# A change to a kernel

A Trainium2 kernel in raw Bass. Each change is traced through the code before it is run; then its result is given, and at the end why.

## The inputs

From the reference program:

~~~python
D_MODEL = 1024
BATCH = 1
SEQ = 256
DEPTH = 2
D_MIX = D_MODEL
SSD_INNER = D_MIX // 2
SSD_HEAD_DIM = 64
SSD_HEADS = SSD_INNER // SSD_HEAD_DIM
SSD_GROUPS = 2
SSD_STATE = 128
SSD_CONV = 4
SSD_CHUNK = 128
SSD_XBC = SSD_INNER + 2 * SSD_GROUPS * SSD_STATE
POOL_WIDTH = D_MIX // 4
POOL_GROUPS = 4
POOL_GROUP_DIM = POOL_WIDTH // POOL_GROUPS
ATTN_WIDTH = D_MIX - SSD_INNER - POOL_WIDTH
ATTN_HEAD_DIM = 64
ATTN_HEADS = ATTN_WIDTH // ATTN_HEAD_DIM
ROPE_DIM = ATTN_HEAD_DIM // 4
ROPE_THETA = 500000.0
MOBA_BLOCK = 256
MOBA_TOPK = 3
MOBA_QCHUNK = 64
D_FF = 2816
RMS_EPS = 1e-6
OFF_Z = 0
OFF_XBC = OFF_Z + SSD_INNER
OFF_DT = OFF_XBC + SSD_XBC
OFF_POOL = OFF_DT + SSD_HEADS
OFF_Q = OFF_POOL + POOL_WIDTH
OFF_K = OFF_Q + ATTN_WIDTH
OFF_V = OFF_K + ATTN_WIDTH
IN_COLS = OFF_V + ATTN_WIDTH
GRID_W = 64
CTX_LEN = 256
HEAD_DIM = 64
N_HEADS_A = 8
N_KV_A = 2
N_HEADS_B = 8
N_KV_B = 2
G_A = N_HEADS_A // N_KV_A
G_B = N_HEADS_B // N_KV_B
QA = N_HEADS_A * HEAD_DIM
def setup_inputs(seed=0):
    out = dict(first_inputs(seed))
    for name, value in second_inputs(seed + 1).items():
        if name != "x":
            out[name + "_2"] = value
    return out
def setup_inputs(seed=0):
    import zlib
    import numpy as np
    out = dict(_drawn_inputs(seed))
    spreads = {}
    factors = {'conv_b': 4.274,
     'ctx_2': 6.201,
     'ada_b_2': 4.182,
     'norm1_g_2': 3.318,
     'norm2_g_2': 3.616,
     'qnorm_a_2': 8.0,
     'knorm_a_2': 8.0,
     'qnorm_b_2': 8.0,
     'knorm_b_2': 8.0,
     'sink_b_2': 8.0}
    for name, (base, spread) in spreads.items():
        noise = np.random.default_rng([zlib.crc32(name.encode()), seed]).standard_normal(out[name].shape)
        drawn = base * np.exp(spread * noise) if base else spread * noise
        out[name] = jnp.asarray(drawn.astype(out[name].dtype))
    for name, factor in factors.items():
        out[name] = (out[name] * factor).astype(out[name].dtype)
    return out
~~~

## The kernel

This version passes the check below. Parts that the changes do not touch are left out, as marked.

~~~python
from contextlib import ExitStack, contextmanager
import numpy as np
import concourse.bass as bass
from concourse import mybir
F32 = mybir.dt.float32
F32R = mybir.dt.float32r
ACT = mybir.ActivationFunctionType
ALU = mybir.AluOpType
AX = mybir.AxisListType.X
P = 128
S = 256
NT = S // P
D = 1024
KD = D // P
DEPTH = 2
# ... lines 16 to 18 left out
FC = 256
FB = FC // P
N1 = F1 // FC
NX = FE // FC
NM = NE * NX
GC = 512
PIECE = 2048
EPS = 1e-6
# ... lines 27 to 32 left out
TALL = NE - len(CAPS)
MID = TALL - 1
NWIDE = MID
SLOTS = sum(CAPS)
OFFS = tuple(sum(CAPS[:i]) for i in range(len(CAPS)))
LAST = NE - 1
# ... lines 39 to 103 left out
        for turn, label in self.loops:
# ... lines 105 to 109 left out
    def loop(self, engine, label, turns, start=0):
        before = dict(self.count)
# ... lines 112 to 121 left out
    of = {"W": iter([(r, j) for r in range(NWIDE) for j in range(NX)]), "M": iter([(MID, j) for j in range(NX)]),
          "N": iter([(r, j) for r in range(TALL, LAST) for j in range(NX)]), "L": iter([(LAST, j) for j in range(NX)])}
# ... lines 124 to 140 left out
HOME = [n % 3 if n < FIRST else (n - FIRST + 3) % RAWS for n in range(len(PIECES))]
# ... lines 142 to 147 left out
def build(nc, T, out, mods, kept):
    ctx = ExitStack()
    with ctx:
# ... lines 151 to 158 left out
        sem = Sems()
# ... lines 160 to 163 left out
        x_hi, x_lo = sb("x_hi", [P, KD, S], F32R), sb("x_lo", [P, KD, S], F32R)
        ht_hi, ht_lo = sb("ht_hi", [P, FB, S], F32R), sb("ht_lo", [P, FB, S], F32R)
        res = sb("res", [P, NT, D])
        xn = sb("xn", [P, NT, D])
        gbc = sb("gbc", [P, D])
        gcol = sb("gcol", [P, 4, KD])
        sg = sb("sg", [P, NT, FC])
        hb = sb("hb", [P, NT, FC])
        st = sb("st", [P, 2, NT])
        sums = sb("sums", [P, 2, NT, 2])
        xscale = sb("xscale", [P, NT])
        ident = sb("ident", [P, P])
# ... lines 176 to 181 left out
        mod = sb("mod", [P, KD, S])
# ... lines 183 to 188 left out
        def over(name, at, shape, dt=F32):
# ... lines 190 to 204 left out
        psum = ctx.enter_context(nc.psum_tensor("psum", [P, 8, 512], F32))
        Y = psum[:, 0:4, :].rearrange("p (t h) n -> p t (h n)", t=NT)
        TB, MB = psum[:, 6, :], psum[:, 7, :]
        def f(ap):
            return ap.bitcast(F32)
# ... lines 210 to 289 left out
        before, count_to = rpart(0, P), rpart(P, P)
# ... lines 291 to 306 left out
        BH = P // 2
# ... lines 308 to 330 left out
        def turned_x(t, k):
            return psum[:, XT[t][k // 2], (k % 2) * P:(k % 2) * P + P]
# ... lines 333 to 339 left out
        def _(sp):
# ... lines 341 to 383 left out
                    sp.wait_ge(sem["res_ready"], seen("res_ready", ada[2] * 2 * NT))
# ... lines 385 to 400 left out
            def layer(l):
                W = {k: T[k][l] for k in ("ff1_w_gate", "ff1_w_up", "ff1_w_down", "w_in", "w_out",
# ... lines 403 to 476 left out
        def _(pool):
            seen = Seen()
            seen.count["ada_row"] = 2
            M = mods
# ... lines 481 to 516 left out
            def link(ins):
                ins.then_inc(sem["pool_step"], 1)
                pool.wait_ge(sem["pool_step"], seen("pool_step"))
            def gains_in():
                pool.wait_ge(sem["x_lo"], seen("x_lo", KD))
# ... lines 522 to 527 left out
                pool.wait_ge(sem["res_ready"], seen("res_ready", 2 * NT))
                pool.sem_inc(sem["past_wait"], 1)
                pool.dma_start(gbc[:], bc(src)).then_inc(sem["gain_row"], 16)
            def pool_branch(l):
                W = T["pool_w"][l]
# ... lines 533 to 604 left out
            for n in range(2):
                pool.wait_ge(sem["a_done"], UNITS + n + 1)
                for j in range(2):
                    pool.wait_ge(sem[f"raw{j}"], 16 * (UNITS + DEPTH + 2 + n))
# ... lines 609 to 621 left out
        def _(pe):
            seen = Seen()
            seen.count.update({"raw0": 16, "raw1": 16, "split0": 1, "split1": 1, "split2": 1, "x_lo": 8, "ada_acc0": 1, "ada_acc1": 1})
            pe.sem_inc(sem["a_done"], 2)
            pe.sem_inc(sem["d_done"], 1)
            par = [0]
            def mm3(o, xh, xl, wh, wl, start, last):
                pe.matmul(o, xh, wh, start=start, stop=False, skip_group_check=True)
                pe.matmul(o, xh, wl, start=False, stop=False, skip_group_check=True)
                return pe.matmul(o, xl, wh, start=False, stop=last, skip_group_check=True)
            def keep_busy(bank, n):
                for _ in range(n):
                    pe.matmul(bank[:, 0:P], ident[:], ident[:], start=True, stop=True)
            def split_in():
                for j in range(2):
                    pe.wait_ge(sem[f"split{j}"], seen(f"split{j}"))
            def wview(n):
                b = par[0]
                return [w[:, b, :, 0:4 * n].rearrange("p j (k n) -> p j k n", n=n) for w in (a_hi, a_lo)]
            fresh = [0]
            def x_in(k):
                if fresh[0] and (fresh[0] == 1 or k % 2 == 0):
# ... lines 644 to 657 stand in the diff
                    arrived = ("x_lo0", "x_lo")[t]
                    for k in range(KD):
                        pe.wait_ge(sem[arrived], seen(arrived))
                        wh, wl = (w[:, b, :, k * FC:(k + 1) * FC] for w in (a_hi, a_lo))
# ... lines 662 to 669 stand in the diff
            def plain_tok(outs, n, c0=0, w=None, last=True, rows=False, between=None, held=None):
                w = w or n
                wh, wl = held or [[v[:, j] for j in range(2)] for v in wview(n)]
                for t in range(NT):
                    for k in range(KD):
                        x_in(k)
                        if between and t and k == 5:
                            between(0)
                        ins = mm3(outs[t], x_hi[:, k, t * P:(t + 1) * P], x_lo[:, k, t * P:(t + 1) * P],
                                  wh[k // 4][:, k % 4, c0:c0 + w], wl[k // 4][:, k % 4, c0:c0 + w],
                                  k == 0, k == KD - 1)
                    if rows and t == 0:
                        ins.then_inc(sem["y0"], 1)
                if last:
                    ins.then_inc(sem["a_done"], 1)
                    par[0] ^= 0 if held else 1
            def plain_tr(outs, n, last=True):
                wh, wl = wview(n)
# ... lines 688 to 695 left out
                if last:
                    ins.then_inc(sem["a_done"], 1)
# ... lines 698 to 700 left out
            def gate_up():
                split_in()
                b = par[0]
                for t in range(NT):
                    for k in range(KD):
                        x_in(k)
                        wh, wl = (w[:, b, :, k * FC:(k + 1) * FC] for w in (a_hi, a_lo))
# ... lines 708 to 710 left out
                    ins.then_inc(sem["a_done"] if t else sem["gu0"], 1)
                par[0] ^= 1
            def down_half(t, h, weights_hi, weights_lo, hidden_hi, hidden_lo, first, last):
                for b in range(FB):
                    wh, wl = (w[:, b * D + h * 512:b * D + h * 512 + 512] for w in (weights_hi, weights_lo))
# ... lines 716 to 727 left out
                ins.then_inc(sem["d_done"], 1)
            def last_downs(by_tiles):
# ... lines 730 to 741 left out
                down_tile(0, w2_hi, w2_lo, ht2_hi, ht2_lo, False, True).then_inc(sem["y0"], 1)
                down_half(1, 0, d_hi, d_lo, ht_hi, ht_lo, False, False)
                pe.wait_ge(sem["ht"], seen("ht"))
                down_half(1, 0, w2_hi, w2_lo, ht2_hi, ht2_lo, False, True).then_inc(sem["y0"], 1)
                down_half(1, 1, d_hi, d_lo, ht_hi, ht_lo, False, False).then_inc(sem["d_done"], 1)
                if by_tiles:
                    turn_rows(0)
                down_half(1, 1, w2_hi, w2_lo, ht2_hi, ht2_lo, False, True).then_inc(sem["d_done"], 1)
            def first_gate_up():
                for half in range(2):
                    pe.wait_ge(sem[f"split{half}"], seen(f"split{half}"))
                    for t in range(NT):
                        for k in range(4 * half, 4 * half + 4):
                            if t == 0:
                                x_in(k)
                            wh, wl = (w[:, 0, :, k * FC:(k + 1) * FC] for w in (a_hi, a_lo))
# ... lines 758 to 760 left out
                        if half:
                            ins.then_inc(sem["a_done"] if t else sem["gu0"], 1)
                par[0] ^= 1
            def turn_hidden():
                for t in range(NT):
                    pe.wait_ge(sem[f"h{t}"], seen(f"h{t}"))
                    for b in range(FB):
                        ins = pe.transpose(TB[:, b * S + t * P:b * S + (t + 1) * P], hb[:, t, b * P:(b + 1) * P], ident[:])
                ins.then_inc(sem["t_psum"], 1)
            def column_sum(q):
                pe.wait_ge(sem[f"ada_acc{q}"], seen(f"ada_acc{q}"))
                for g in range(4):
# ... lines 773 to 783 stand in the diff
                gate_up(); down(True)
                if ada:
                    column_sum(0)
                turn_hidden()
                with seen.loop(pe, label, (n - 3) // 2 - ada):
                    for q in range(2):
                        gate_up(); down(False)
                        if ada:
                            column_sum(1 - q)
                        turn_hidden()
                if ada:
                    gate_up(); down(False); column_sum(1); turn_hidden()
                    gate_up(); down(False); turn_hidden()
                for _ in range((n - 3) % 2):
                    gate_up(); down(False); turn_hidden()
                gate_up()
                last_downs(next_by_tiles)
# ... lines 801 to 827 left out
            def moe_gather():
# ... lines 829 to 831 left out
                for r in range(TALL, NE):
                    i = r - TALL
                    _, at = tall(r)
                    for t in range(NT):
                        of = twice[:, t].rearrange("p a n -> p (a n)") if r == LAST else onehot[t][:, at]
                        b, o = (6 + i // 2, (i % 2) * S) if i < 4 else (3, 0)
                        ins = pe.transpose(psum[0:summed(r), b, o + t * P:o + (t + 1) * P], of, ident[:])
                for r in range(TALL, NE):
                    rows, at = tall(r)
# ... lines 841 to 850 left out
            def moe_gate_up(c):
# ... lines 852 to 858 left out
                rows, at = (P, None) if r < TALL or r == LAST else tall(r)
                for t in range(2 if r < TALL else 1):
                    if t and c:
                        pe.wait_ge(sem["m_ht"], c)
                    for k in range(KD):
# ... lines 864 to 867 left out
                        wh, wl = (w[:, c % 2, :, k * FC:(k + 1) * FC] for w in (a_hi, a_lo))
                        o = psum[0:rows, banks_of(c)[t], :].rearrange("p (a n) -> p a n", n=FC)
                        if r == LAST or r == MID and t:
                            both = (x_both if r == LAST else b2)[:, k, :]
# ... lines 872 to 882 left out
            def moe_down(c):
# ... lines 884 to 891 left out
                for t in range(2 if r < TALL else 1):
                    for h in range(2):
                        for b in range(FB):
                            wh, wl = (w[c % 2][:, b * D + h * 512:b * D + h * 512 + 512] for w in (down_hi, down_lo))
# ... lines 896 to 966 left out
            def to_x(busy=0, after=5, step=1):
                keep_busy(TB, busy)
                for t in range(NT):
                    pe.wait_ge(sem["xn_ready"], seen("xn_ready"))
                    for k in range(KD):
                        if t and k == KD // 2:
                            pe.wait_ge(sem["xn_ready"], seen("xn_ready"))
                        ins = pe.transpose(psum[:, k // 2, (k % 2) * S + t * P:(k % 2) * S + (t + 1) * P],
                                           xn[:, t, k * P:(k + 1) * P], ident[:])
                        if t and k % 2:
                            ins.then_inc(sem["xt_psum"], 1)
                keep_busy(TB, after)
                fresh[0] = step
            def event(name):
                pe.wait_ge(sem[name], seen(name))
            def mixer():
# ... lines 983 to 996 left out
                def z_tile(t):
                    wh, wl = wview(GC)
# ... lines 999 to 1002 left out
                        ins.then_inc(sem["a_done"], 1)
# ... lines 1004 to 1107 left out
            for l in range(DEPTH):
                if l == 0:
                    to_x(after=18)
                    seen("res_ready", 2 * NT)
                ffn("pe_ff1", N1, True, l == 0, l > 0)
# ... lines 1113 to 1124 stand in the diff
                split_in(); plain_tok([psum[:, b + t, 0:256] for t in range(NT)], 256)
            event("heads_out"); event("heads_out")
            event("roped2")
            for y in range(2):
                for g in range(4):
# ... lines 1130 to 1166 left out
            for p in range(PAIRS):
# ... lines 1168 to 1173 left out
                for v in range(2):
# ... lines 1175 to 1177 left out
                    for j in range(4):
                        ins = pe.transpose(psum[:, 4 + v, j * P:(j + 1) * P], prob2[p % 2][:, v, j * P:(j + 1) * P], ident[:])
                    ins.then_inc(sem["pT2_psum"], 1)
            pe.wait_ge(sem["pT2"], 2 * PAIRS)
            values(PAIRS - 2)
# ... lines 1183 to 1189 stand in the diff
                    event("conv_free")
                split_in(); plain_tr(halves((b, b + 1)), GC)
            fresh[0] = 1
            for c in range(2):
                split_in(); plain_tok([psum[:, 2 * t + c, :] for t in range(NT)], GC, rows=c == 1)
            to_x(14)
            split_in(); plain_tr([TB[0:NE, 0:S]], NE)
# ... lines 1197 to 1202 left out
        def _(act):
            seen = Seen()
            seen.count.update({"a_done": 2, "y_done": 1, "raw0": 16, "raw1": 16})
            par = [0]
            def go(*a, **k):
                return nc.scalar.activation(*a, **k)
            def link(ins):
                ins.then_inc(sem["act_step"], 1)
                act.wait_ge(sem["act_step"], seen("act_step"))
            def event(name):
                act.wait_ge(sem[name], seen(name))
            def unit():
                act.wait_ge(sem["a_done"], seen("a_done"))
            def unit_skip():
                seen("a_done")
            def split_piece(j, n=PIECE, early=0):
                if j == 0:
                    act.wait_ge(sem["a_done"], seen("a_free") - early)
                act.wait_ge(sem[f"raw{j}"], seen(f"raw{j}", 16))
                go(a_hi[:, par[0], j, 0:n], raw[:, j, 0:n], ACT.Copy).then_inc(sem["hi"], 1)
                par[0] ^= j
# ... lines 1224 to 1233 left out
                act.wait_ge(sem["d_done"], seen("d_free"))
# ... lines 1235 to 1256 left out
            def ffn(label, n, nxt, split=False, scaled=False, by_tiles=False):
                period(0, None if split else PIECE, scaled=scaled)
                with seen.loop(act, label, (n - 2) // 2):
                    for _ in range(2):
                        period(1, PIECE, scaled=scaled)
                if n % 2:
                    period(1, PIECE, scaled=scaled)
                period(1, nxt, True, scaled=scaled)
                table(ACT.Sqrt)
                for t in range(NT):
                    at = slice(t * P, (t + 1) * P)
                    event("t_psum")
                    go(ht2_hi[:, :, at], TB.rearrange("p (b s) -> p b s", s=S)[:, :, at], ACT.Copy).then_inc(sem["ht_hi"], 1)
                    if t == 0 and not by_tiles:
                        split_piece(0)
            def table(func):
                c = 1 + (ACT.Sqrt, ACT.Silu, ACT.Exp).index(func)
                go(warm[:, c:c + 1], warm[:, 0:1], func)
            def root(t, width, double):
                go(st[:, 1, t:t + 1], st[:, 0, t:t + 1], ACT.Sqrt, scale=(4.0 if double else 1.0) / width,
                   bias=epsc[:, 1:2] if double else epsc[:, 0:1]).then_inc(sem["root"], 1)
            squared = mod[:].rearrange("p k s -> p (k s)")
            def pre_norm(src=lambda t: res[:, t, :], wait=lambda t: event("res_ready"), tiles=range(NT)):
# ... lines 1280 to 1284 left out
            def squares(src, of, t, h, mean_of, done):
                at = slice(h * GC, (h + 1) * GC)
# ... lines 1287 to 1290 left out
                go(st[:, 1, t:t + 1], sums[:, of, t, 1:2], ACT.Sqrt, bias=sums[:, of, t, 0:1]).then_inc(sem["root"], 1)
            def passage(wait, mean_of=None, piece=False):
                for t in range(NT):
                    if mean_of:
                        for h in range(2):
                            wait(t, h)
                            squares(Y[:, t, :], 1, t, h, mean_of, "squared")
                        sums_root(1, t, "squared")
                    if t == 0:
                        if piece:
                            split_piece(1)
                        event("res_ready")
                        pre_norm(tiles=(0,))
                    else:
                        for h in range(2):
                            event("res_ready")
                            squares(res[:, 1, :], 0, 1, h, D, "squared")
                        sums_root(0, 1, "squared")
            def rows_done(t, h):
# ... lines 1310 to 1315 left out
            def ffn_done(n):
                def wait(t, h):
                    if t == 0 and h == 0:
                        event("y0")
                    elif t and h == 0:
                        event("y0")
                    elif t:
                        act.wait_ge(sem["d_done"], seen("y_done", n))
                return wait
            def to_x(shifted=True):
                event("scale")
                for k in range(KD):
                    if k % 2 == 0:
                        event("xt_psum")
                    both = dict(bias=gcol[:, 1, k:k + 1], scale=gcol[:, 3, k:k + 1])
                    ins = go(x_hi[:, k, :], psum[:, k // 2, (k % 2) * S:(k % 2) * S + S], ACT.Identity, **both)
# ... lines 1332 to 1347 stand in the diff
                    for t in range(NT):
                        squares(Y[:, t, :], 1, t, 0, mean_of, "squared")
                    event("y0")
                else:
                    event("y0")
                    squares(Y[:, 0, :], 1, 0, 0, mean_of, "squared")
                squares(Y[:, 0, :], 1, 0, 1, mean_of, "squared")
                y_root(0, 3 if of_mixer else 2)
# ... lines 1356 to 1361 left out
                wait()
# ... lines 1363 to 1366 left out
                for t in range(NT):
                    event("res_ready"); event("res_ready")
                    go(squared[:, t * D:(t + 1) * D], res[:, t, :], ACT.Square, accum_out=st[:, 0, t:t + 1]).then_inc(sem["act_step"], 1)
# ... lines 1370 to 1372 left out
                go(xscale[:], st[:, 0, :], ACT.Sqrt, scale=1.0 / D, bias=epsc[:, 0:1]).then_inc(sem["root"], 1)
                table(ACT.Silu)
                event("xscale")
            def mixer():
# ... lines 1377 to 1429 left out
                go(xn[:, :, 512:768], MB.rearrange("p (t n) -> p t n", t=NT), ACT.Copy).then_inc(sem["pool_out"], 1)
# ... lines 1431 to 1447 left out
            for l in range(DEPTH):
                if l == 0:
# ... lines 1450 to 1452 left out
                    to_x(False)
                    split_half(1)
                act.wait_ge(sem["consts_in"], 1)
                go(cs[:].rearrange("p k r -> p r k"), small[:, 128:144].rearrange("p (r k) -> p r k", k=KD), ACT.Silu).then_inc(sem["silu_c"], 1)
                ffn("act_ff1", N1, 4 * 8, l > 0, l > 0)
                passage(ffn_done(N1), D / 4, True)
                to_x(False); mixer()
# ... lines 1460 to 1473 stand in the diff
            for t in range(NT):
                for v in range(2):
                    ins = go(q5[:, t, 0, v], heads(psum[:, 4 + t, v * 256:(v + 1) * 256]), ACT.Copy)
            ins.then_inc(sem["heads_out"], 1)
            act.wait_ge(sem["heads_out"], 1)
            qsq3 = qsq.rearrange("p (t n) -> p t n", t=NT)
            go(qsq3[:, :, 0:512], qq[:, :, 0:512], ACT.Square).then_inc(sem["q_out"], 1)
# ... lines 1481 to 1495 left out
            go(qsq3[:, :, 512:1024], qq[:, :, 512:1024], ACT.Square).then_inc(sem["q_out"], 1)
            go(ksq[:, 512:1024], kk[:, 2:4, :].rearrange("p t n -> p (t n)"), ACT.Square).then_inc(sem["squares"], 1)
            event("sum_ready")
            go(rms, rms, ACT.Sqrt, scale=1.0 / 64, bias=epsc[:, 0:1]).then_inc(sem["head_root"], 1)
# ... lines 1500 to 1504 left out
            go(ksq[:, 0:512], kk[:, 0:2, :].rearrange("p t n -> p (t n)"), ACT.Square).then_inc(sem["squares"], 1)
            event("sum_ready")
            go(ctx_rms, ctx_rms, ACT.Sqrt, scale=1.0 / 64, bias=epsc[:, 0:1]).then_inc(sem["head_root"], 1)
# ... lines 1508 to 1510 left out
            go(x_hi[:, 0:4, :], blocks[:, 0:4], ACT.Copy).then_inc(sem["qk_hi2"], 1)
            go(x_hi[:, 4:8, :], blocks[:, 4:8], ACT.Copy).then_inc(sem["qk_hi2"], 1)
            event("qk2_psum")
            go(k_hi, psum[:, 4:6, :], ACT.Copy).then_inc(sem["qk_hi2"], 1)
            def exps(p):
                act.wait_ge(sem["amax"], 4 * DEPTH + p + 1)
                h = heads_of(p)
                for v in range(2):
                    n = 2 * p + v
                    go(prob2[p % 2][:, v, :], psum[:, 2 * (p % 2) + v, :], ACT.Exp, scale=rms[:, h][:, v:v + 1], bias=sm2[:, 1, n:n + 1],
                       accum_out=sm2[:, 2, n:n + 1]).then_inc(sem["probs2"], 1)
# ... lines 1522 to 1532 left out
            def values_out(n, half=None):
                k, q, at = out_of(n, half)
                act.wait_ge(sem["pv2_psum"], 2 * n + (1 if half == 0 else 2))
                go(out_t[64:P, k, q], psum[64:P, 5 if half else 7, at].rearrange("p (g q) -> p g q", q=P), ACT.Copy).then_inc(sem["out_v1"], 1)
            def out_hi(k, done):
                act.wait_ge(sem["out_v1"], done)
                act.wait_ge(sem["out_v0"], done)
                go(x_hi[:, k:k + 2, :], out_t[:, k:k + 2, :], ACT.Copy).then_inc(sem["x_hi"], 2)
# ... lines 1541 to 1551 left out
                    out_hi(p - 11, 2)
            table(ACT.Sqrt)
            for half in range(2):
                values_out(3, half)
                out_hi(4 + 2 * half, 4 + half)
# ... lines 1557 to 1563 stand in the diff
                    split_a()
                unit()
                go(cg, psum[:, 4 + 2 * half:6 + 2 * half, :].rearrange("p b (h s) -> p (b h) s", s=S), ACT.Copy).then_inc(sem["cg"], 1)
                split_a(); unit()
                split_a(); unit()
# ... lines 1569 to 1571 left out
            for k in range(KD):
                go(x_hi[:, k, :], mod[:, k, :], ACT.Copy).then_inc(sem["x_hi"], 1)
# ... lines 1574 to 1582 left out
            def hi(n):
# ... lines 1584 to 1595 left out
                of = raws[HOME[n]]
                if n < 2:
                    to, of = a_hi[:, 0, :, n * D:(n + 1) * D], of.rearrange("p (i n) -> p i n", n=D)
                go(to, of, ACT.Copy).then_inc(sem["m_hi"], 1)
            def gathered2(pair):
                act.wait_ge(sem["m_xg"], pair + 1)
                for k in (2 * pair, 2 * pair + 1):
                    of = psum[:, k // 2, (k % 2) * S:(k % 2) * S + P + BH]
# ... lines 1604 to 1606 left out
            def gathered(k):
                act.wait_ge(sem["m_xg"], KD // 2 + k + 1)
                bank = k % 3
                go(xg_hi[:, k, :], psum[:, bank, 0:PLAIN], ACT.Identity, bias=gcol[:, 1, k:k + 1],
                   scale=gcol[:, 3, k:k + 1])
                go(x_both[:, k, 0:P // 2], psum[:, bank, PLAIN:SLOTS], ACT.Identity, bias=gcol[:, 1, k:k + 1],
                   scale=gcol[:, 3, k:k + 1]).then_inc(sem["m_xg_hi"], 1)
# ... lines 1614 to 1644 left out
            def moe_hidden_hi(c):
                r, j = ORDER[c]
                act.wait_ge(sem["m_turned"], c + 1)
                of = psum[:, banks_of(c)[0], :]
# ... lines 1649 to 1687 left out
        def _(dve):
            seen = Seen()
            seen.count.update({"a_done": 2, "y_done": 1})
            par = [0]
            dve.sem_inc(sem["ada_row"], 2)
            dve.sem_inc(sem["x_lo"], KD)
# ... lines 1694 to 1701 left out
            def link(ins):
                ins.then_inc(sem["dve_step"], 1)
                dve.wait_ge(sem["dve_step"], seen("dve_step"))
            def event(name, n=1):
                dve.wait_ge(sem[name], seen(name, n))
            def unit():
                dve.wait_ge(sem["a_done"], seen("a_done"))
            def unit_skip(n=1):
                seen("a_done", n)
            def split_piece(j, n=PIECE):
                event("hi")
                V.tensor_tensor(a_lo[:, par[0], j, 0:n], raw[:, j, 0:n], f(a_hi[:, par[0], j, 0:n]),
                                ALU.subtract).then_inc(sem[f"split{j}"], 1)
                par[0] ^= j
# ... lines 1716 to 1764 left out
            def ffn(label, n, nxt, scale=None, ada=False, split=False, by_tiles=False):
                s = scale or (lambda u: None)
                period(0, None if split else PIECE, s(0))
                with seen.loop(dve, label, (n - 2) // 2) as i:
                    for q in range(2):
                        period(1, PIECE, s(i * 2 + (1 + q)), q if ada else None)
                if n % 2:
                    period(1, PIECE, s(n - 2))
                period(1, nxt, s(n - 1), last=True)
                for t in range(NT):
                    at = slice(t * P, (t + 1) * P)
                    event("ht_hi")
                    V.tensor_tensor(ht2_lo[:, :, at], TB.rearrange("p (b s) -> p b s", s=S)[:, :, at], f(ht2_hi[:, :, at]),
                                    ALU.subtract).then_inc(sem["ht"], 1)
                    if t == 0 and not by_tiles:
                        split_piece(0)
                unit_skip(n)
            def inverse(t):
                event("root")
                link(V.reciprocal(st[:, 1, t:t + 1], st[:, 1, t:t + 1]))
            def normed_x(t, x):
                for c in (slice(0, D),) if t == 0 else (slice(0, D // 2), slice(D // 2, D)):
                    V.tensor_scalar(xn[:, t, c], x[:, c], st[:, 1, t:t + 1], None, ALU.mult).then_inc(sem["xn_ready"], 1)
# ... lines 1788 to 1791 left out
            def column_scale(n_gain=1, extra=None):
                event("gain", 16 * n_gain)
                if extra:
                    event(extra)
                V.scalar_tensor_tensor(gcol[:, 3, :], gcol[:, 2, :], 1.0, gcol[:, 0, :], ALU.add, ALU.mult).then_inc(sem["scale"], 1)
            def to_x(n_gain=1):
                for pair in range(KD // 2):
                    event("x_hi", 2)
                    for k in (2 * pair, 2 * pair + 1):
                        of = psum[:, k // 2, (k % 2) * S:(k % 2) * S + S]
                        if n_gain < 3:
                            V.scalar_tensor_tensor(x_lo[:, k, :], of, gcol[:, 3, k:k + 1], f(x_hi[:, k, :]),
                                                   ALU.mult, ALU.subtract).then_inc(sem["x_lo"], 1)
                            continue
                        if k % 2 == 0:
                            link(V.tensor_scalar(mod[:, k, :], of, gcol[:, 3, k:k + 1], gcol[:, 1, k:k + 1], ALU.mult, ALU.add))
                        V.tensor_tensor(x_lo[:, k, :], mod[:, k, :], f(x_hi[:, k, :]), ALU.subtract).then_inc(sem["x_lo"], 1)
            def rows_done(t, h):
# ... lines 1810 to 1815 left out
            def ffn_done(n):
                def wait(t, h):
                    if t == 0 and h == 0:
                        event("y0")
                    elif t and h == 0:
                        event("y0")
                    elif t:
                        dve.wait_ge(sem["d_done"], seen("y_done", n))
                return wait
            def first_sum(of, t, done, eps):
                event(done)
                V.tensor_scalar(sums[:, of, t, 0:1], sums[:, of, t, 0:1], eps, None, ALU.add).then_inc(sem["sum_ready"], 1)
            def passage(wait, eps=None, piece=False, n_gain=1):
                event("gain_row", 16)
                column_scale(n_gain)
                for t in range(NT):
                    for h in range(2):
                        at = slice(h * GC, (h + 1) * GC)
                        wait(t, h)
# ... lines 1835 to 1841 left out
                        if not eps:
                            link(ins)
                            V.tensor_tensor(res[:, t, at], res[:, t, at], xn[:, t, at], ALU.add).then_inc(sem["res_ready"], 1)
                    if eps:
                        link(ins)
                        inverse(t)
                        for h in range(2):
                            at = slice(h * GC, (h + 1) * GC)
                            V.scalar_tensor_tensor(res[:, t, at], xn[:, t, at], st[:, 1, t:t + 1], res[:, t, at],
                                                   ALU.mult, ALU.add).then_inc(sem["res_ready"], 1)
                    if t == 0 and piece:
                        split_piece(1)
                first_sum(0, 1, "squared", EPS)
                seen("squared")
# ... lines 1856 to 1866 stand in the diff
                at = slice(h * GC, (h + 1) * GC)
                return V.tensor_tensor(xn[:, t, at], Y[:, t, at], gbc[:, at], ALU.mult)
            def added(t):
                inverse(t)
                for h in range(2):
# ... lines 1872 to 1877 stand in the diff
                if of_mixer:
                    unit()
                    for t in range(NT):
                        first_sum(1, t, "squared", eps)
                        weighted(t, 0)
                    event("y0")
                else:
                    event("y0")
# ... lines 1886 to 1896 left out
                wait()
# ... lines 1898 to 1907 left out
            def by_row(u):
                return lambda t: xscale[:, t:t + 1]
            def mixer():
# ... lines 1911 to 1977 left out
                scale = 64.0 ** -0.5
# ... lines 1979 to 2025 left out
                V.tensor_copy(mark(), epsc[:, 0:1]).then_inc(sem["xn_ready"], 3)
# ... lines 2027 to 2029 left out
                for j in range(2):
                    event("hi")
                    V.tensor_tensor(wo_lo[:, j, :], wo_raw[:, j, :], f(wo_hi[j][:]), ALU.subtract).then_inc(sem[f"split{j}"], 1)
                context_add(1, psum[:, 4, :])
            dve.wait_ge(sem["x_in"], 16)
            V.tensor_copy(mark(), res[:, 0, 0:1]).then_inc(sem["res_ready"], 2 * NT)
# ... lines 2036 to 2038 left out
            for l in range(DEPTH):
                if l == 0:
                    pre_norm()
                    split_half(0)
                    column_scale()
                    to_x()
                    split_half(1)
                dve.wait_ge(sem["consts_in"], 1)
                event("silu_c")
                ffn("dve_ff1", N1, 4 * 8, by_row if l else None, ada=True, split=l > 0)
                passage(ffn_done(N1), 4 * EPS, True)
# ... lines 2050 to 2059 stand in the diff
            def gained(t, y):
                x = kk[:, t, y * P:(y + 1) * P].rearrange("p (h d) -> p h d", d=64)
                return V.tensor_tensor(x, x, qkg[:, 2 + y:3 + y, :].broadcast_to(list(x.shape)), ALU.mult)
            tmp = mod[:].rearrange("p k s -> p (k s)").rearrange("p (i h d) -> p i h d", i=4, d=32)
            def turned(x, t, nh):
# ... lines 2065 to 2067 left out
                    ins = V.tensor_tensor(tmp[:, i, 0:nh], x[:, :, :, side], tb, ALU.mult)
                link(ins)
                V.tensor_tensor(x[:, :, :, 0], tmp[:, 0, 0:nh], tmp[:, 1, 0:nh], ALU.subtract)
                return V.tensor_tensor(x[:, :, :, 1], tmp[:, 2, 0:nh], tmp[:, 3, 0:nh], ALU.add)
            def turned_q(y):
# ... lines 2073 to 2079 stand in the diff
            V.tensor_scalar(nsink, nsink, -1.0, None, ALU.mult)
            V.tensor_copy(band_r[:], band[:])
            V.tensor_copy(ident_r, ident[:]).then_inc(sem["band_r"], 1)
            turned_q(0)
            split_a(4 * 256)
            column_scale(3)
            to_x(3)
# ... lines 2087 to 2091 left out
            V.reduce_sum(rms[:, 40:48], ksq[:, 512:1024].rearrange("p (h d) -> p h d", d=64), AX).then_inc(sem["sum_ready"], 1)
# ... lines 2093 to 2105 left out
            V.reduce_sum(ctx_rms, ksq[:, 0:512].rearrange("p (h d) -> p h d", d=64), AX).then_inc(sem["sum_ready"], 1)
# ... lines 2107 to 2114 left out
            for y in range(2):
                event("qk_hi2")
                V.tensor_tensor(x_lo[:, 4 * y:4 * y + 4, :], blocks[:, 4 * y:4 * y + 4], f(x_hi[:, 4 * y:4 * y + 4, :]),
                                ALU.subtract).then_inc(sem["q_split2"], 1)
            event("qk_hi2")
            V.tensor_tensor(k_lo, psum[:, 4:6, :], f(k_hi), ALU.subtract).then_inc(sem["q_split2"], 1)
            def maxima(p):
                y, t, g = pair_of(p)
                c = slice(2 * p, 2 * p + 2)
                dve.wait_ge(sem["scores"], 4 * DEPTH + p + 1)
# ... lines 2125 to 2132 left out
            def normed(p):
# ... lines 2134 to 2143 left out
            def values_out(n, half=None):
                k, q, at = out_of(n, half)
                dve.wait_ge(sem["pv2_psum"], 2 * n + (1 if half == 0 else 2))
                V.tensor_copy(out_t[0:64, k, q], psum[0:64, 4 if half else 6, at].rearrange("p (g q) -> p g q", q=P)).then_inc(sem["out_v0"], 1)
            def out_lo(k):
                event("x_hi", 2)
                V.tensor_tensor(x_lo[:, k:k + 2, :], out_t[:, k:k + 2, :], f(x_hi[:, k:k + 2, :]), ALU.subtract).then_inc(sem["x_lo"], 2)
            maxima(0)
            for p in range(PAIRS):
# ... lines 2153 to 2155 left out
                if p in (2, 4, 7, 9):
                    split_piece(int(p in (4, 9)))
                if p > 4 and p % 4 == 1:
                    values_out(p // 4 - 1)
                if p in (12, 14):
                    out_lo(p - 12)
            values_out(3, 0)
            out_lo(4)
# ... lines 2164 to 2171 stand in the diff
            V.memset(zT[:, :, S + 1:S + 2], 0.0)
            banks = ((4, 2, 0), (6, 4, 2))
            def blocks4(b):
                return psum[:, b:b + 2, :].rearrange("p b (h s) -> p (b h) s", s=S)
            for half in range(2):
                if half:
                    split_a()
                unit()
# ... lines 2180 to 2202 left out
            for k in range(KD):
                event("x_hi")
                V.tensor_tensor(x_lo[:, k, :], mod[:, k, :], f(x_hi[:, k, :]), ALU.subtract).then_inc(sem["x_lo"], 1)
# ... lines 2206 to 2241 left out
            def piece_lo(n):
# ... lines 2243 to 2245 left out
                of = raws[HOME[n]]
                if n < 2:
                    h, o = (w[:, 0, :, n * D:(n + 1) * D] for w in (a_hi, a_lo))
                    of = of.rearrange("p (i n) -> p i n", n=D)
# ... lines 2250 to 2272 left out
            for t in range(NT):
                for r in range(TALL, NE):
                    rows, at = tall(r)
# ... lines 2276 to 2415 left out
def kernel(**inputs):
# ... lines 2417 to 2425 left out
    T = {}
    for name, a in arrays.items():
        T[name] = nc.dram_tensor(f"in_{name}", a.shape, F32, kind="ExternalInput").ap()
# ... lines 2429 to 2434 left out
~~~

## The check

Each version is built for the chip and then run in the instruction-level simulator with its race detector on. The run must end, and the outputs must be finite and agree with the reference within bounds. A version can fail by a data race, a semaphore race, a deadlock, NaN or inf, wrong values, a read of memory that it has not written, or a refusal by the build. The simulator fills memory that was never written with NaN and refuses most reads of bytes that still belong to an earlier tile.

## Change 1, to the kernel above

~~~diff
--- before.py
+++ after.py
@@ -644,14 +644,28 @@
                     pe.wait_ge(sem["x_lo"], seen("x_lo", fresh[0]))
                 if k == KD - 1:
                     fresh[0] = 0
-            def turn_rows(t):
+            def turn_rows(t, of=res, ready="res_ready"):
                 for k in range(KD):
                     if k % (KD // 2) == 0:
-                        pe.wait_ge(sem["res_ready"], seen("res_ready"))
-                    ins = pe.transpose(turned_x(t, k), res[:, t, k * P:(k + 1) * P], ident[:])
+                        pe.wait_ge(sem[ready], seen(ready))
+                    ins = pe.transpose(turned_x(t, k), of[:, t, k * P:(k + 1) * P], ident[:])
                     if k % 2:
                         ins.then_inc(sem["xt_psum"], 1)
-            def gate_up_by_tiles():
+            def turn_normed(t):
+                turn_rows(t, xn, "xn_ready")
+            def plain_by_tiles(outs, n):
+                wh, wl = wview(n)
+                for t in range(NT):
+                    arrived = ("x_lo0", "x_lo")[t]
+                    for k in range(KD):
+                        pe.wait_ge(sem[arrived], seen(arrived))
+                        ins = mm3(outs[t], x_hi[:, k, t * P:(t + 1) * P], x_lo[:, k, t * P:(t + 1) * P],
+                                  wh[:, k // 4, k % 4, :], wl[:, k // 4, k % 4, :], k == 0, k == KD - 1)
+                    if t == 0:
+                        turn_normed(1)
+                ins.then_inc(sem["a_done"], 1)
+                par[0] ^= 1
+            def gate_up_by_tiles(normed):
                 split_in()
                 b = par[0]
                 for t in range(NT):
@@ -662,8 +676,10 @@
                         ins = mm3(psum[:, 4 + t, :].rearrange("p (a n) -> p a n", n=FC),
                                   x_hi[:, k, t * P:(t + 1) * P], x_lo[:, k, t * P:(t + 1) * P],
                                   wh, wl, k == 0, k == KD - 1)
-                        if t == 0 and k == 5:
+                        if t == 0 and k == 5 and not normed:
                             turn_rows(1)
+                    if t == 0 and normed:
+                        turn_normed(1)
                     ins.then_inc(sem["a_done"] if t else sem["gu0"], 1)
                 par[0] ^= 1
             HELD = [[v.rearrange("p (k n) -> p k n", n=GC) for v in w] for w in ([h[:] for h in wo_hi], [wo_lo[:, j, :] for j in range(2)])]
@@ -773,11 +789,11 @@
                     ins = pe.matmul(MB[32 * g:32 * g + 32, 0:AQ], ones[:].broadcast_to([P, 32]), adaa[:, q, g * AQ:(g + 1) * AQ],
                                     start=True, stop=True)
                 ins.then_inc(sem["ada_sum"], 1)
-            def ffn(label, n, ada=False, halved=False, by_tiles=False, next_by_tiles=False):
+            def ffn(label, n, ada=False, halved=False, by_tiles=False, next_by_tiles=False, normed=False):
                 if halved:
                     first_gate_up()
                 elif by_tiles:
-                    gate_up_by_tiles()
+                    gate_up_by_tiles(normed)
                 else:
                     gate_up()
                 turn_hidden()
@@ -1113,12 +1129,11 @@
                 seen("res_ready", 2 * NT)
                 to_x(16); mixer()
                 ffn("pe_ff2", N1, True, by_tiles=True, next_by_tiles=l + 1 < DEPTH)
-            keep_busy(TB, 16)
-            to_x()
+            turn_normed(0)
             for n, b in enumerate((4, 6, 4)):
                 if n == 2:
                     event("heads_out")
-                split_in(); plain_tok([psum[:, b + t, :] for t in range(NT)], GC)
+                split_in(); (plain_tok if n else plain_by_tiles)([psum[:, b + t, :] for t in range(NT)], GC)
             to_x(after=0)
             event("heads_out")
             for b in (6, 0):
@@ -1183,7 +1198,7 @@
             fresh[0] = 1
             for c in range(2):
                 split_in(); plain_tok([psum[:, 2 * t + c, :] for t in range(NT)], GC, rows=c == 1)
-            to_x(20); ffn("pe_ffn", N1)
+            turn_normed(0); ffn("pe_ffn", N1, by_tiles=True, normed=True)
             to_x(30)
             for c, b in enumerate((4, 2, 0, 6, 4, 2)):
                 if c >= 4:
@@ -1332,16 +1347,66 @@
                     if shifted and k % 2:
                         ins = go(mod[:, k, :], psum[:, k // 2, (k % 2) * S:(k % 2) * S + S], ACT.Identity, **both)
                     ins.then_inc(sem["x_hi"], 1)
-            def x_tile(t, pairs):
+            def x_tile(t, pairs, shifted=False):
+                at = slice(t * P, (t + 1) * P)
                 for pair in pairs:
                     event("xt_psum")
                     for k in (2 * pair, 2 * pair + 1):
-                        go(x_hi[:, k, t * P:(t + 1) * P], turned_x(t, k), ACT.Identity, bias=gcol[:, 1, k:k + 1],
-                           scale=gcol[:, 3, k:k + 1]).then_inc(sem["x_hi"], 1)
+                        both = dict(bias=gcol[:, 1, k:k + 1], scale=gcol[:, 3, k:k + 1])
+                        ins = go(x_hi[:, k, at], turned_x(t, k), ACT.Identity, **both)
+                        if shifted and k % 2:
+                            ins = go(mod[:, k, at], turned_x(t, k), ACT.Identity, **both)
+                        ins.then_inc(sem["x_hi"], 1)
             def y_root(t, n):
                 act.wait_ge(sem["squared"], seen("squared", n))
                 event("sum_ready")
                 go(st[:, 1, t:t + 1], sums[:, 1, t, 1:2], ACT.Sqrt, bias=sums[:, 1, t, 0:1]).then_inc(sem["root"], 1)
+            def x_squares(t, h):
+                event("res_ready")
+                at = slice(h * GC, (h + 1) * GC)
+                go(xn[:, t, at], res[:, t, at], ACT.Square, scale=D ** -0.5, accum_out=sums[:, 0, t, h:h + 1]).then_inc(sem["squared"], 1)
+            def x_root(t, n):
+                act.wait_ge(sem["squared"], seen("squared", n))
+                event("sum_ready")
+                go(st[:, 1, t:t + 1], sums[:, 0, t, 1:2], ACT.Sqrt, bias=sums[:, 0, t, 0:1]).then_inc(sem["root"], 1)
+            def y_squares(t, h, mean_of):
+                go((sg, hb)[h][:].rearrange("p t n -> p (t n)"), Y[:, t, h * GC:(h + 1) * GC], ACT.Square, scale=mean_of ** -0.5,
+                   accum_out=sums[:, 1, t, h:h + 1]).then_inc(sem["squared"], 1)
+            def normed_passage(mean_of, wait):
+                event("y0")
+                for h in range(2):
+                    y_squares(0, h, mean_of)
+                y_root(0, 2)
+                x_squares(0, 0)
+                x_squares(0, 1)
+                x_root(0, 2)
+                split_piece(0)
+                event("y0")
+                y_squares(1, 0, mean_of)
+                event("scale")
+                x_tile(0, range(3), True)
+                wait()
+                y_squares(1, 1, mean_of)
+                x_tile(0, (3,), True)
+                y_root(1, 2)
+                x_squares(1, 0)
+                x_squares(1, 1)
+                x_root(1, 2)
+                x_tile(1, range(4), True)
+                split_piece(1)
+            def added_passage():
+                x_squares(0, 0)
+                x_squares(1, 0)
+                x_squares(0, 1)
+                x_root(0, 3)
+                event("scale")
+                x_tile(0, range(4), True)
+                x_squares(1, 1)
+                x_root(1, 1)
+                split_piece(0)
+                x_tile(1, range(4), True)
+                split_piece(1)
+                table(ACT.Silu)
             def passage_by_tiles(mean_of, wait, of_mixer):
                 if of_mixer:
                     unit()
@@ -1460,14 +1525,13 @@
                 split_piece(0, early=1)
                 split_piece(1)
                 passage_by_tiles(D, unit, True)
-                ffn("act_ff2", N1, PIECE, True, True, l + 1 < DEPTH)
+                ffn("act_ff2", N1, PIECE, True, True, True)
                 if l + 1 < DEPTH:
                     passage_by_tiles(D / 4, lambda: act.wait_ge(sem["d_done"], seen("y_done", N1)), False)
-            passage(ffn_done(N1), D / 4, True)
+            normed_passage(D / 4, lambda: act.wait_ge(sem["d_done"], seen("y_done", N1)))
             q5 = qq.rearrange("p t (y g v d) -> p t y v g d", y=2, v=2, d=64)
             def heads(ap):
                 return ap.rearrange("p (g d) -> p g d", d=64)
-            to_x()
             act.wait_ge(sem["ctx_in"], 16)
             pre_norm(lambda t: ctxr[:, t, :], lambda t: None)
             unit()
@@ -1557,7 +1621,7 @@
             unit()
             split_a()
             unit()
-            passage(None); to_x(); table(ACT.Silu); ffn("act_ffn", N1, PIECE)
+            added_passage(); ffn("act_ffn", N1, PIECE, True)
             passage(None, None, True); to_x()
             for half in range(2):
                 if half:
@@ -1856,11 +1920,18 @@
                 normed_x(0, res[:, 0, :])
                 inverse(1)
                 normed_x(1, res[:, 1, :])
-            def x_tile(t, pairs):
+            def x_tile(t, pairs, shifted=False):
                 done = ("x_lo0", "x_lo")[t]
+                at = slice(t * P, (t + 1) * P)
                 for pair in pairs:
                     event("x_hi", 2)
                     for k in (2 * pair, 2 * pair + 1):
+                        if shifted:
+                            if k % 2 == 0:
+                                link(V.tensor_scalar(mod[:, k, at], turned_x(t, k), gcol[:, 3, k:k + 1], gcol[:, 1, k:k + 1],
+                                                     ALU.mult, ALU.add))
+                            V.tensor_tensor(x_lo[:, k, at], mod[:, k, at], f(x_hi[:, k, at]), ALU.subtract).then_inc(sem[done], 1)
+                            continue
                         V.scalar_tensor_tensor(x_lo[:, k, t * P:(t + 1) * P], turned_x(t, k), gcol[:, 3, k:k + 1],
                                                f(x_hi[:, k, t * P:(t + 1) * P]), ALU.mult, ALU.subtract).then_inc(sem[done], 1)
             def weighted(t, h):
@@ -1872,6 +1943,63 @@
                     at = slice(h * GC, (h + 1) * GC)
                     V.scalar_tensor_tensor(res[:, t, at], xn[:, t, at], st[:, 1, t:t + 1], res[:, t, at],
                                            ALU.mult, ALU.add).then_inc(sem["res_ready"], 1)
+            def halves_normed(t):
+                inverse(t)
+                for h in range(2):
+                    at = slice(h * GC, (h + 1) * GC)
+                    V.tensor_scalar(xn[:, t, at], res[:, t, at], st[:, 1, t:t + 1], None, ALU.mult).then_inc(sem["xn_ready"], 1)
+            def normed_passage(eps, wait):
+                event("gain_row", 16)
+                column_scale(3)
+                event("y0")
+                first_sum(1, 0, "squared", eps)
+                weighted(0, 0)
+                event("squared")
+                link(weighted(0, 1))
+                added(0)
+                first_sum(0, 0, "squared", EPS)
+                seen("squared")
+                halves_normed(0)
+                split_piece(0)
+                event("y0")
+                first_sum(1, 1, "squared", eps)
+                weighted(1, 0)
+                x_tile(0, range(2), True)
+                wait()
+                event("squared")
+                link(weighted(1, 1))
+                x_tile(0, (2,), True)
+                added(1)
+                first_sum(0, 1, "squared", EPS)
+                seen("squared")
+                x_tile(0, (3,), True)
+                halves_normed(1)
+                x_tile(1, range(4), True)
+                split_piece(1)
+            def added_passage():
+                event("gain_row", 16)
+                column_scale(3)
+                unit()
+                def add(t, h):
+                    at = slice(h * GC, (h + 1) * GC)
+                    link(weighted(t, h))
+                    V.tensor_tensor(res[:, t, at], res[:, t, at], xn[:, t, at], ALU.add).then_inc(sem["res_ready"], 1)
+                add(0, 0)
+                add(1, 0)
+                first_sum(0, 0, "squared", EPS)
+                first_sum(0, 1, "squared", EPS)
+                event("y0")
+                add(0, 1)
+                seen("squared", 2)
+                halves_normed(0)
+                x_tile(0, range(2), True)
+                unit()
+                add(1, 1)
+                x_tile(0, range(2, 4), True)
+                halves_normed(1)
+                x_tile(1, range(4), True)
+                split_piece(0)
+                split_piece(1)
             def passage_by_tiles(eps, wait, of_mixer):
                 event("gain_row", 16)
                 column_scale()
@@ -2050,10 +2178,9 @@
                 to_x(); mixer()
                 split_a()
                 passage_by_tiles(EPS, unit, True)
-                ffn("dve_ff2", N1, PIECE, by_row, ada=True, split=True, by_tiles=l + 1 < DEPTH)
+                ffn("dve_ff2", N1, PIECE, by_row, ada=True, split=True, by_tiles=True)
                 if l + 1 < DEPTH:
                     passage_by_tiles(4 * EPS, lambda: dve.wait_ge(sem["d_done"], seen("y_done", N1)), False)
-            passage(ffn_done(N1), 4 * EPS, True, 3)
             def scaled(x, n, c):
                 x = x.rearrange("p t (h d) -> p (t h) d", d=64)
                 return V.tensor_tensor(x, x, rms[:, c:c + n].unsqueeze(2).broadcast_to([P, n, 64]), ALU.mult)
@@ -2073,7 +2200,7 @@
                 event("q_gained")
                 for t in range(NT):
                     link(turned(qq[:, t, y * 512:(y + 1) * 512], t, 8))
-            to_x(3)
+            normed_passage(4 * EPS, lambda: dve.wait_ge(sem["d_done"], seen("y_done", N1)))
             pre_norm(lambda t: ctxr[:, t, :])
             event("att_in", 16 * 10)
             split_a()
@@ -2164,8 +2291,8 @@
             values_out(3, 1)
             out_lo(6)
             split_a()
-            passage(rows_done, n_gain=3)
-            to_x(3); ffn("dve_ffn", N1, PIECE)
+            added_passage()
+            ffn("dve_ffn", N1, PIECE, split=True)
             passage(ffn_done(N1), None, True, 3)
             to_x(3)
             V.memset(zT[:, :, 0:1], 0.0)
~~~

### Trace

1. Hunks in order.
 - PE: `turn_rows` gains `of`/`ready`; `turn_normed` transposes `xn` on `xn_ready`; `plain_by_tiles` is new; `gate_up_by_tiles(normed)` moves the tile-1 turn to after k=7.
 - PE calls: `to_x()` becomes `turn_normed(0)` before the q/k/v units and before `pe_ffn`; `keep_busy` goes.
 - ACT: shifted `x_tile` (x_hi, mod), `x_squares` (scratch xn), `x_root`, `y_squares` (scratch sg, hb), `normed_passage`, `added_passage`; the ff2 tail and first `act_ffn` period no longer split.
 - DVE: shifted `x_tile`, `halves_normed`, both passages, matching `ffn` flags.

2. `xn_ready` and `xt_psum`. `turn_rows` waits at k=0 and k=4, so two per tile. `halves_normed` increments once per half. That is 4 and 4 per passage, where the old pair was 3 and 3. `xt_psum` rises on odd k, 4 per tile; ACT's `x_tile` takes one per pair: 3+1+4 in the normed passage and 4+4 in the added one. Both balance.

3. Can `split_in()` before `plain_by_tiles` deadlock? DVE's `split_piece(1)` comes after `x_tile(1, range(4), True)`, which needs `turn_normed(1)`, which PE issues after `split_in()`. The piece sequence matters. `ffn` ends with `period(1, nxt, ...)`, and for ff1 `nxt` is 4*8 while the passage's pieces are whole PIECEs, so they are two different units. The unit taken by n=0 is therefore the `nxt=PIECE` one, split in the last period; the pieces split in the passage belong to n=1. PE is a unit behind the split. The body of `period` is left out, but the tail and passage pieces are plainly extra to it. No cycle appears.

4. The same question for `pe_ffn`. The two w_out units are split at p = 2, 4, 7, 9. DVE's `split_a()` after `out_lo(6)` is the first gate unit, issued before `added_passage()`. The passage's pieces are the second unit, formerly made in `period(0, PIECE)`, now skipped by `split=True`. ACT calls `split_piece(0)`, then tile 1, then `split_piece(1)`; DVE calls both at the end. `hi` and `x_hi` are separate semaphores, so the different interleaving does not mix counts.

5. `normed_passage`, `squared` counted from zero. ACT increments in the order y(0,0), y(0,1), x(0,0), x(0,1), y(1,0), y(1,1), x(1,0), x(1,1). DVE waits 1 for `first_sum(1, 0)`, 2 before `weighted(0, 1)`, 3 for `first_sum(0, 0)`, skips 4, waits 5 for `first_sum(1, 1)`, 6 before `weighted(1, 1)`, 7 for `first_sum(0, 1)`, skips 8. ACT's roots wait 2, 4, 6, 8. `sum_ready` 1..4 matches y0, x0, y1, x1 on both sides.

6. PSUM collision between ACT squares and DVE `weighted`? Y tile 0 is banks 0-1, tile 1 banks 2-3. Bank 0 is read by DVE after squared 1, bank 1 after 2, bank 2 after 5, bank 3 after 6. The PSUM page of the Trainium skill makes even read against read a collision, and each of these is preceded by the ACT read's completion.

7. Progress in that passage. DVE's `x_tile(0, range(2))` needs ACT's `x_tile(0, range(3))`, which needs PE's turn after `last_downs`; PE needs only `halves_normed(0)`. DVE's pair 2 follows `weighted(1, 1)`, whose squared 6 ACT issues after its pair 2. ACT's pair 3 needs PE only. `y_root(1, 2)` needs `sum_ready` 3, already given. Tile 1's turn waits on `x_lo0` 8, given at DVE's pair 3, before `halves_normed(1)`. The chain runs to its end.

8. `added_passage`. `add` order on DVE is (0,0), (1,0), (0,1), (1,1), the order of ACT's `x_squares`. DVE waits squared 1 (tile 0 half 0) and 2 (tile 1 half 0), each the sum it then alters; `seen("squared", 2)` brings it to 4. ACT's `x_root(0, 3)` waits 3 and `x_root(1, 1)` waits 4. ACT's `x_tile(0)` stands before `x_squares(1, 1)`; DVE does pairs 0-1, then `unit()`, `add(1, 1)`, then pairs 2-3, so neither stops the other. `y0`: one increment (`rows=c==1`), one event. `rows_done` is left out, so its two `unit()` calls cannot be compared, but two out-projection units need two.

9. Are banks whole before reading? After the first `unit()` banks 0 and 2 are done and PE writes 1 and 3. Bank 1 is read after `y0`, bank 3 after the second `unit()`. PE is never writing a bank being read.

10. xn as ACT scratch. `x_squares` writes `xn[:, t, at]` after `res_ready`, which sits on the DVE op that last read that half. `halves_normed` rewrites it after `root`, itself behind the squares' own `squared` wait. PE reads only after `xn_ready`. Tile 1 squares touch other columns than PE's tile 0 read. `st[:, 1, t]` is rewritten by `x_root` only after both `res_ready` of that tile, hence after `added(t)` read it.

11. sg and hb as scratch. Their last readers are DVE's product and PE's `turn` in `last_downs`; ACT passed `t_psum` for both tiles in the ffn tail. [P, NT, FC] flattens to 512, matching one half.

12. mod and x_hi. In `x_tile`, odd k's `x_hi` sits on the mod write, so DVE's `event("x_hi", 2)` covers both. Even k's mod is written by DVE and linked before its read, as the Vector page requires of a same-engine read-after-write. ACT's ctx `pre_norm` may write mod through `squared` while DVE finishes tile 1; its lines and the sender of `ctx_in` are left out. The exposure is not widened: DVE still ends its mod reads with `x_lo` 8.

13. Turned banks. XT is left out. Bank 4 is mid-group at k=5 in the old tile path, so XT[1] cannot hold it. The new turn of tile 1 comes later, after all eight `x_lo0`, so every tile-0 turned bank has been read. n=1 writes banks 6, 7 only after tile 1's eight `x_lo` waits. A mid-group start does not arise: the turn now falls between groups.

14. Operands. `wh[:, k // 4, k % 4, :]` of `wview(512)` is [P, 512] within 2048 columns; the output is one full bank. `gu0` is attached to the matmul held in `ins` after `turn_normed(1)` is emitted; `turn_normed` has its own local `ins`, so the increment stays on the matmul. The group is complete there.

15. Other counters. `res_ready` is 4 per passage on ACT, and Pool's `gbc` reload waits 4, after the last `weighted`. `x_lo` stays 8 per passage for Pool's `gains_in`. `gain` 48, `gain_row` 16 and one `scale` are unchanged. Tile 0 uses `x_lo0` on both sides. `fresh[0]` is 0 at both new starts, consumed in earlier units.

16. Weighing. Counts, bank orders and scratch lifetimes close. The riskiest new access is ACT's square scratch in xn, closed by `event("res_ready")` and the `root` wait in `inverse`. What remains open lies in left-out lines: XT, `period`, `rows_done` and the ctx guard. The forecast is a pass.

Verdict before the run: it passes the check (chance of passing: 77 in 100).

### Result

The version passed the check. It also gave the right result on a Trainium2 chip.

## Why change 1 passed

A near version failed with a data race:

~~~text
RaceCondition: Single-core race (core 0)
READ(mod) without proper synchronization with prior op WRITE(mod) which is DVE instruction #1002, but this READ is only synchronized with DVE instructions through #1001.
Prior Instruction I-19889 : DVE TensorScalarPtr wait:S[x_hi]>=94 out=[dt.float32@mod_set+1024:[[2048, 128], [1, 128]]] in=[dt.float32@psum_set:[[4096, 128], [1, 128]], dt.float32@gcol_set+28:[[32, 128], [1, 1]], dt.float32@gcol_set+12:[[32, 128], [1, 1]]] op0=AluOpType.mult reverse0=False op1=AluOpType.add reverse1=False apply_transpose=False is_tensor_scalar_addr=False is_scalar_tensor_tensor=False is_tensor_tensor_scan=False negate_second_output=False  update:S[dve_step]++1
[cut]
~~~

From that version to this one:

~~~diff
--- before.py
+++ after.py
@@ -1968,7 +1968,6 @@
                 wait()
                 event("squared")
-                ins = weighted(1, 1)
+                link(weighted(1, 1))
                 x_tile(0, (2,), True)
-                link(ins)
                 added(1)
                 first_sum(0, 1, "squared", EPS)
~~~

The easiest place to break is the new pair of writer and reader of `mod` in DVE's shifted `x_tile`. A `tensor_scalar` writes `mod[:, k, at]` and the next op reads it. The Vector page of the Trainium skill says queue order alone does not make such a read safe. Only `link` orders it, by adding one to `dve_step` and waiting for the next value of `seen("dve_step")`.

That wait counts increments and does not name their source. It covers the op that a `link` marks only if every earlier op's increment on the counter is counted first. `link(weighted(1, 1))` does this: its increment is counted and waited for before `x_tile(0, (2,), True)` starts.

In the near version `ins = weighted(1, 1)` came before the tile and `link(ins)` after it. The increment sat on the earlier op, but its count was taken later. It could therefore meet the wait that `x_tile` meant for its own `tensor_scalar`.

The message fits. The writer is DVE #1002, with `mod_set+1024`, `gcol_set+28` and `gcol_set+12`, which is k = 4, tile 0, the even k of pair 2. The reader is ordered only through #1001. The message does not print the reader; it is likely the `V.tensor_tensor` into `x_lo` just after. #1001 is likely `weighted(1, 1)`.

The trace in hindsight. The forecast was right. Step 12 decided it, with "Even k's mod is written by DVE and linked before its read". That is true, but the step never counted `dve_step` across `link(weighted(1, 1))` and the links inside `x_tile`, which is where the near version broke.

Step 3 inferred the lead of the split over PE without the body of `period`. Step 8 left the units of `rows_done` uncompared, step 12 left open whether the ctx `pre_norm` writes `mod`, and step 13 lacked XT. "PE is never writing a bank being read" in step 9 also needs XT for the turned tiles. The pass settles these doubts for the simulator's check. The chip run shows only a right result there.

To carry over. When a change places a helper that waits on a shared step counter between other ops of the same engine, check that no earlier op's increment on that counter is left to be counted after an access that relies on the helper's wait.
